# A change to a kernel

A Trainium2 kernel in raw Bass. Each change is traced through the code before it is run; then its result is given, and at the end why.

## The inputs

From the reference program:

~~~python
D_MODEL = 1024
BATCH = 1
SEQ = 256
DEPTH = 2
DEC_BATCH = 8
DEC_SEQ = 1
PAST_LEN = 2048
PAGE_SIZE = 128
N_EVEN = (DEPTH + 1) // 2
N_ODD = DEPTH // 2
MIX_WIDTH = D_MODEL
HG_HEADS = 4
HG_DK = 128
HG_DV = MIX_WIDTH // 2 // HG_HEADS
GLA_HEADS = 4
GLA_DV = MIX_WIDTH // 2 // GLA_HEADS
GLA_DK = GLA_DV // 2
GLA_RANK = 16
GLA_GATE_NORM = 16.0
ML_HEADS = 4
ML_DV = MIX_WIDTH // ML_HEADS
ML_DK = ML_DV // 2
CONV_W = 4
ML_QK = 2 * ML_HEADS * ML_DK
D_FF_DENSE = 2816
D_FF_EXPERT = 3584
N_EXPERTS = 8
TOP_K = 2
CHUNK = 64
EPS = 1e-5
ALPHA = (2.0 * DEPTH) ** 0.25
BETA = (8.0 * DEPTH) ** -0.25
EVEN_WIDTHS = (HG_HEADS * HG_DK, HG_HEADS * HG_DK, HG_HEADS * HG_DV, HG_HEADS * HG_DV,
               GLA_HEADS * GLA_DK, GLA_HEADS * GLA_DK, GLA_HEADS * GLA_DV, GLA_HEADS * GLA_DV,
               GLA_RANK)
EVEN_IN = (2 * HG_HEADS * HG_DK + 2 * HG_HEADS * HG_DV + 2 * GLA_HEADS * GLA_DK
           + 2 * GLA_HEADS * GLA_DV + GLA_RANK)
F32 = jnp.float32
~~~

The reference program's inputs, by name, type and shape:

~~~text
x_prompt: float32 [1, 256, 1024]
x_sample: float32 [8, 1, 1024]
state_hgrn: float32 [1, 8, 4, 128, 128]
state_gla: float32 [1, 8, 4, 64, 128]
state_mlstm_C: float32 [1, 8, 4, 128, 256]
state_mlstm_n: float32 [1, 8, 4, 128]
state_mlstm_m: float32 [1, 8, 4]
state_mlstm_conv: float32 [1, 8, 3, 1024]
w_in_even: float32 [1, 1024, 3600]
hg_lower_bounds: float32 [2, 512]
w_gk: float32 [1, 16, 256]
b_gk: float32 [1, 256]
gn_hg: float32 [1, 128]
gn_gla: float32 [1, 128]
w_out_even: float32 [1, 1024, 1024]
w1_dense: float32 [1, 1024, 2816]
w3_dense: float32 [1, 1024, 2816]
w2_dense: float32 [1, 2816, 1024]
w_in_odd: float32 [1, 1024, 3080]
b_gate_odd: float32 [1, 8]
conv_w: float32 [1, 4, 1024]
conv_b: float32 [1, 1024]
hn_w: float32 [1, 1024]
w_out_odd: float32 [1, 1024, 1024]
w_router: float32 [1, 1024, 8]
w1_moe: float32 [1, 8, 1024, 3584]
w3_moe: float32 [1, 8, 1024, 3584]
w2_moe: float32 [1, 8, 3584, 1024]
ln1_g: float32 [2, 1024]
ln1_b: float32 [2, 1024]
ln2_g: float32 [2, 1024]
ln2_b: float32 [2, 1024]
~~~

## The kernel

This version passes the check below. Parts that the changes do not touch are left out, as marked.

~~~python
import concourse.bass as bass
from concourse import mybir
from contextlib import ExitStack
import numpy as np
F32 = mybir.dt.float32
F32R = mybir.dt.float32r
I32 = mybir.dt.int32
U32 = mybir.dt.uint32
ALU = mybir.AluOpType
ACT = mybir.ActivationFunctionType
AX = mybir.AxisListType
P = 128
D = 1024
KD = D // P
NP_ = 256
NS = 8
N = NP_ + NS
# ... lines 18 to 30 left out
MH = 4
MDV = 256
ML_SCALE = 128 ** -0.5
# ... lines 34 to 59 left out
SAMPLES_BEHIND = [[], [0, 1], [2, 3], [4, 5], [6, 7]]
PAIRS = len(SAMPLES_BEHIND) - 1
# ... lines 62 to 75 left out
def bc(ap, shape):
    return ap.to_broadcast(list(shape))
def decoder_step(nc, A):
    ctx = ExitStack()
    with ctx:
        def sb(name, shape, dt=F32):
            return ctx.enter_context(nc.sbuf_tensor(name, shape, dt))
        def sem(name):
            return ctx.enter_context(nc.semaphore(name))
# ... lines 85 to 101 left out
        SQ = sb("SQ", [P, KD, N])
# ... lines 103 to 112 left out
        def vec_(n, i=0, w=1):
            a = VEC[n][0] + i
            return vec[:, a:a + w]
        ident, ones = con_("ident"), con_("ones")
        eps, one = con_("eps"), con_("one")
        cur = [0]
        def region(cols, rows=P):
            a = cur[0]
            cur[0] += cols
            assert cur[0] <= ARENA, cur[0]
            return arena[0:rows, a:a + cols]
# ... lines 124 to 134 left out
        S = region(KT * P).rearrange("p (j n) -> p j n", j=KT)
# ... lines 136 to 154 left out
        qk = region(KD * N).rearrange("p (j n) -> p j n", j=KD)
# ... lines 156 to 163 left out
        Cout = region(MH * 257).rearrange("p (h n) -> p h n", h=MH)
        acol = region(2 * MH).rearrange("p (s h) -> p s h", s=2)
# ... lines 166 to 172 stand in the diff
        bcrow = region(NP_ + 3 * NS, MH)
# ... lines 174 to 180 stand in the diff
        xtok = region(3 * D).rearrange("p (t n) -> p t n", t=3)
        sE = region(BLK)
# ... lines 183 to 207 left out
        state0_loaded, state1_loaded, conv_loaded = sem("state0_loaded"), sem("state1_loaded"), sem("conv_loaded")
        psum_ready = sem("psum_ready")
        bank_free = [sem(f"bank_free{b}") for b in range(8)]
        act_own, dve_own, pool_own = sem("act_own"), sem("dve_own"), sem("pool_own")
# ... lines 212 to 225 left out
        u_ready, conv_done, qk_ready, v1_ready, og_ready = (sem("u_ready"), sem("conv_done"), sem("qk_ready"),
                                                            sem("v1_ready"), sem("og_ready"))
        lgi_ready, lga_ready, lgl_ready, rows_ready, exprow_ready = (sem("lgi_ready"), sem("lga_ready"), sem("lgl_ready"),
                                                                     sem("rows_ready"), sem("exprow_ready"))
# ... lines 230 to 236 stand in the diff
                                                                         sem("sel_ready"), sem("jobs_ready"), sem("more_ready"))
        racc_ready = sem("racc_ready")
# ... lines 239 to 261 left out
        jobs = ["gr"] + [("z", i) for i in range(4)] + [("glag", 0), ("glag", 1)] + [("z", i) for i in range(4, 28)]
        jobs += [("kt", m) for m in range(KT // 2)] + [("vt", m) for m in range(HV // 2)] + [("vst", 0), ("vst", 1)]
        jobs += [("sc", 0), ("sc", 1), ("u0", 0), ("u1", 0), ("sc", 2), ("sc", 3), ("o", 0),
                 ("u0", 1), ("u1", 1)]
        for c in range(1, NC + 1):
            if c < NC - 1:
                jobs += [("u0", c + 1), ("u1", c + 1)]
            if c < NC:
                jobs += [("o", c)]
            for b in SAMPLES_BEHIND[c]:
                jobs += [("vb0", b), ("vb1", b)]
            if c >= 2:
                jobs += [("os", c - 2)]
        jobs += [("os", NC - 1)] + [("ss", h) for h in range(HV)] + [("mix", 0, j) for j in range(KD)] + [("mean", 0), ("var", 0)]
# ... lines 276 to 282 stand in the diff
            if h < MH:
                jobs += [("kt1", h), ("sc1", h), ("en", h)]
            for b in SAMPLES_BEHIND[h]:
                jobs += [("wb", b, 0), ("wb", b, 1)]
            if h == 0:
# ... lines 288 to 300 stand in the diff
        J = {n: i for i, n in enumerate(jobs)}
        NJOB = len(jobs)
        assert len(J) == NJOB
# ... lines 304 to 307 left out
        tiles += [(LS[("w13", f)], i, (n, f)) for f in range(FD) for i, n in enumerate(("h1", "h3"))]
        TIN1 = len(tiles)
        tiles += [(LS[("w_in1", i - i % 3)], i % 3, ("y", i)) for i in range(24)]
        TOUT1 = len(tiles)
# ... lines 312 to 315 left out
        def wait_slot_used(eng, load):
            if load in last_tile:
                eng.wait_ge(low_ready, last_tile[load] + 1)
            else:
                eng.wait_ge(psum_ready, J[("mix", 1, load - LS[("w2", 0)])] + 1)
        def see(eng, name):
            eng.wait_ge(psum_ready, J[name] + 1)
            return bank[J[name] % 8]
        def freed(name):
            return bank_free[J[name] % 8]
        class Own:
            def __init__(self, eng, s):
                self.eng, self.s, self.n = eng, s, 0
            def settle(self, ins):
                ins.then_inc(self.s, 1)
                self.n += 1
                self.eng.wait_ge(self.s, self.n)
            def start(self, ins):
                ins.then_inc(self.s, 1)
                self.n += 1
            def wait(self):
                self.eng.wait_ge(self.s, self.n)
# ... lines 338 to 370 left out
        def _(pe):
            at = [0]
            def job(name):
                assert jobs[at[0]] == name, (jobs[at[0]], name)
                n = at[0]
                at[0] += 1
                if n >= 8:
                    pe.wait_ge(bank_free[n % 8], n // 8)
                return bank[n % 8]
            def done(ins):
                ins.then_inc(psum_ready, 1)
# ... lines 382 to 385 left out
            def product(out, lhs, rhs, k):
                for c in range(k):
                    mm = pe.matmul(out, lhs(c), rhs(c), start=(c == 0), stop=(c == k - 1))
                return mm
# ... lines 390 to 393 left out
            def projection(first, last, stage):
                for g in range(first, last):
                    out = job(tiles[g][2])[:, 0:N]
                    pe.wait_ge(low_ready, g + 1)
                    for c in range(KD):
                        if g == first:
                            pe.wait_ge(xl_ready, KD * stage + c + 1)
                        w = slice(c * P, (c + 1) * P)
                        mm = split_product(out, whi[:, g % NSPLIT, w], wlo[:, g % NSPLIT, w], Xh[:, c, :], Xl[:, c, :],
                                           c == 0, c == KD - 1)
                    done(mm)
# ... lines 405 to 511 left out
            def layernorm(n, squares=True):
# ... lines 513 to 516 left out
                for k in range(KD):
                    pe.wait_ge(r_ready, KD * n + k + 1)
                    mm = pe.matmul(out[:, 0:N], ones, R[:, k, :], start=(k == 0), stop=(k == KD - 1))
                mm.then_inc(psum_ready, 1)
                out = job(("var", n)) if n < 3 else bank[1]
                for k in range(KD):
                    pe.wait_ge(sq_ready, KD * n + k + 1)
                    mm = pe.matmul(out[:, 0:N], ones, SQ[:, k, :], start=(k == 0), stop=(k == KD - 1))
                mm.then_inc(psum_ready, 1)
            pe.wait_ge(y_ready, HV)
            projection(TOUT0, T13, 1)
            layernorm(0)
            pe.wait_ge(x_ready, KD)
            projection(T13, TIN1, 2)
            for j in range(KD):
# ... lines 532 to 536 left out
                    mm = pe.matmul(out[:, 0:N], w[:, f * P:(f + 1) * P], hT[:, f, :], start=(f == 0), stop=(f == FD - 1))
                done(mm)
            layernorm(1)
# ... lines 540 to 546 stand in the diff
                for i in range(4):
                    mm = pe.transpose(out[:, i * P:(i + 1) * P], v1[:, 2 * m + i // 2, (i % 2) * P:(i % 2 + 1) * P], ident)
                done(mm)
            for m in range(2):
                out = job(("vs1", m))
                for i in range(4):
                    mm = pe.transpose(out[0:NS, i * P:(i + 1) * P], v1[:, 4 * m + i, NP_:N], ident)
                done(mm)
            def spread_two(h):
                for b in SAMPLES_BEHIND[h]:
# ... lines 557 to 570 stand in the diff
                mm = pe.transpose(out[:, s * MH:(s + 1) * MH], rows[:, 0, s * P:(s + 1) * P], ident[0:MH, 0:MH])
            done(mm)
            pe.wait_ge(exprow_ready, 1)
            pe.wait_ge(qk_ready, KD)
            picks = [bc(ident[0:MH, h:h + 1], [MH, P]) for h in range(MH)]
# ... lines 576 to 578 left out
            done(mm)
            for h in range(2):
                done(pe.matmul(job(("bc", h))[:, 0:NP_], picks[h], bcrow[:, 0:NP_], start=True, stop=True))
            for h in range(MH):
                q, k = qk[:, h, :], qk[:, MH + h, :]
# ... lines 584 to 586 left out
                done(mm)
                out = job(("sc1", h))
                pe.matmul(out[:, 0:NP_], k[:, 0:P], q[:, 0:NP_], start=True, stop=True)
                done(pe.matmul(out[:, NP_:NP_ + P], k[:, P:NP_], q[:, P:NP_], start=True, stop=True))
                done(pe.matmul(job(("en", h))[:, 0:NP_], picks[h], enrow, start=True, stop=True))
# ... lines 592 to 598 stand in the diff
                pr = Pr[:, h % 2, :]
                out = job(("num", h))
                for v in range(2):
                    c0 = h * MDV + v * P
                    pe.matmul(out[:, v * NP_:(v + 1) * NP_], vtok[:, 0, c0:c0 + P], pr[:, 0:NP_], start=True, stop=False)
                    mm = pe.matmul(out[:, v * NP_ + P:(v + 1) * NP_], vtok[:, 1, c0:c0 + P], pr[:, NP_:NP_ + P],
                                   start=False, stop=True)
                done(mm)
# ... lines 607 to 614 stand in the diff
                    pe.matmul(out[:, 0:MDV], kw[:, h % 2, s, :], vtok[:, s, h * MDV:(h + 1) * MDV],
                              start=(s == 0), stop=(s == 1))
                for s in range(2):
                    mm = pe.matmul(out[:, MDV:MDV + 1], kw[:, h % 2, s, :], one, start=(s == 0), stop=(s == 1))
                done(mm)
# ... lines 620 to 627 stand in the diff
                done(product(job(("hm", h))[:, 0:N], lambda c: ones, lambda c: h1[:, 2 * h + c, :], 2))
            for h in range(MH):
                pe.wait_ge(hsq_ready, h + 1)
                done(product(job(("hv", h))[:, 0:N], lambda c: ones, lambda c: SQ[:, 2 * h + c, :], 2))
            pe.wait_ge(y1_ready, MH)
            projection(TOUT1, NT, 4)
            layernorm(2)
            pe.wait_ge(x_ready, 3 * KD)
            for t, (t0, n) in enumerate(TT):
                done(product(job(("lg", t))[0:n, 0:NE], lambda c: X[:, c, t0:t0 + n], lambda c: wrout[:, c, :], KD))
            for t, (t0, n) in enumerate(TT):
                for a in range(2):
# ... lines 640 to 642 left out
                    done(mm)
            pe.wait_ge(sel_ready, 1)
            out = job("rank")
            for t in range(3):
                for s in range(t + 1):
                    mm = pe.matmul(out[:, t * NE:(t + 1) * NE], con_("before") if s == t else ones, sel[:, s, :],
                                   start=(s == 0), stop=(s == t))
            done(mm)
            done(product(job("count")[:, 0:NE], lambda c: ones, lambda c: sel[:, c, :], 3))
# ... lines 652 to 736 left out
        def _(act):
# ... lines 738 to 748 left out
            def round_input(src, k):
                A_(Xh[:, k, :], src[:, k, :], ACT.Copy).then_inc(xh_ready, 1)
            def round_tile(g):
                load, part, _ = tiles[g]
                act.wait_ge(slot_loaded[load % RING], 16 * (load // RING + 1))
                if g >= NSPLIT:
                    act.wait_ge(psum_ready, J[tiles[g - NSPLIT][2]] + 1)
                A_(whi[:, g % NSPLIT, :], ring[:, load % RING, part * D:(part + 1) * D], ACT.Copy).then_inc(high_ready, 1)
# ... lines 757 to 764 left out
            def take(name, out, func, n=N, rows=P, **kw):
                return A_(out, see(act, name)[0:rows, 0:n], func, **kw)
            take("gr", gr_sb, ACT.Copy, rows=RANK).then_inc(freed("gr"), 1)
            act.wait_ge(freed("gr"), 1)
            act.nop().then_inc(gr_ready, 1)
            for h in range(HG):
                round_tile(h + NSPLIT)
                take(("z", h), g0[:, h, :], ACT.Sigmoid).then_inc(sig_ready, 1)
                take(("z", h), k0[:, h, :], ACT.Sigmoid, scale=-1.0).then_inc(freed(("z", h)), 1)
            for h in range(HG):
                round_tile(4 + h + NSPLIT)
                take(("z", 4 + h), q0[:, h, :], ACT.Silu).then_inc(freed(("z", 4 + h)), 1)
            for h in range(HV):
                round_tile(8 + h + NSPLIT)
                take(("z", 8 + h), gate0[:, h, :], ACT.Silu).then_inc(freed(("z", 8 + h)), 1)
# ... lines 780 to 784 left out
            A_(glt[:, 1], glt[:, 1], ACT.Ln, bias=one).then_inc(gla_l_ready, 1)
            for j in range(GPAIR):
                round_tile(16 + j + NSPLIT)
                take(("z", 16 + j), k0[:, HG + j, :], ACT.Copy).then_inc(freed(("z", 16 + j)), 1)
            for j in range(GPAIR):
# ... lines 790 to 794 left out
                own.wait()
                act.nop().then_inc(freed(("z", 18 + j)), 1)
            for h in range(HG):
                round_tile(20 + h + NSPLIT)
                take(("z", 20 + h), v0[:, h, :], ACT.Copy).then_inc(freed(("z", 20 + h)), 1)
# ... lines 800 to 805 left out
            own.wait()
# ... lines 807 to 809 left out
            for h in range(HG, HV):
                round_tile(20 + h + NSPLIT)
                take(("z", 20 + h), v0[:, h, :], ACT.Copy).then_inc(freed(("z", 20 + h)), 1)
            for h in range(HV):
                act.wait_ge(freed(("z", 20 + h)), J[("z", 20 + h)] // 8 + 1)
# ... lines 815 to 820 left out
            for m in range(HV // 2):
                act.wait_ge(freed(("vt", m)), J[("vt", m)] // 8 + 1)
                act.nop().then_inc(vtok_ready, 1)
            for m in range(2):
                take(("vst", m), vsh[:, m * 512:(m + 1) * 512], ACT.Copy, n=512, rows=NS).then_inc(vsh_ready, 1)
            for c in range(NC):
                own.start(A_(o0[:, :, c * CH:(c + 1) * CH], see(act, ("o", c))[:, :].rearrange("p (h t) -> p h t", h=HV),
                             ACT.Copy))
                own.wait()
                act.nop().then_inc(freed(("o", c)), 1)
            for g in range(PAIRS):
                own.start(A_(o0[:, :, NP_ + 2 * g:NP_ + 2 * g + 2],
                             see(act, ("os", g))[:, 0:HV * 2].rearrange("p (h t) -> p h t", h=HV), ACT.Copy))
                own.wait()
                act.nop().then_inc(freed(("os", g)), 1)
            act.nop().then_inc(o_ready, 1)
            for h in range(HV):
                A_(SQ[:, h, :], o0[:, h, :], ACT.Square).then_inc(osq_ready, 1)
            for h in range(HV):
                take(("ss", h), SQ[:, h, :], ACT.Ln, scale=1.0 / P, bias=eps).then_inc(freed(("ss", h)), 1)
            for h in range(HV):
                act.wait_ge(freed(("ss", h)), J[("ss", h)] // 8 + 1)
                A_(SQ[:, h, :], SQ[:, h, :], ACT.Exp, scale=-0.5).then_inc(rms_ready, 1)
# ... lines 844 to 848 left out
            def layernorm(n):
                for k in range(KD):
                    if k % 2 == 0:
                        act.wait_ge(centred, KD // 2 * n + k // 2 + 1)
                    A_(SQ[:, k, :], R[:, k, :], ACT.Square).then_inc(sq_ready, 1)
# ... lines 854 to 856 left out
                else:
                    act.wait_ge(psum_ready, NJOB + 2)
# ... lines 859 to 862 left out
                A_(nm[:], nm[:], ACT.Exp, scale=-0.5).then_inc(rstd_ready, 1)
                for k in range(KD):
                    act.wait_ge(scaled, KD * n + k + 1)
                    A_(X[:, k, :], R[:, k, :], ACT.Identity, bias=vec_(LN_OF[n][1], k)).then_inc(x_ready, 1)
                    if n < 2:
                        A_(Xh[:, k, :], R[:, k, :], ACT.Identity, bias=vec_(LN_OF[n][1], k)).then_inc(xh_ready, 1)
            layernorm(0)
            for f in range(FD):
# ... lines 871 to 873 left out
                act.nop().then_inc(freed(("h1", f)), 1)
# ... lines 875 to 883 left out
            act.dma_start(n0, A["n0"]).then_inc(conv_loaded, 16)
            act.wait_ge(vtok_ready, HV // 2)
            act.dma_start(state[:, 0:8192], A["state1"]).then_inc(state1_loaded, 16)
# ... lines 887 to 889 left out
            A_(rows[:, 2, :], rows[:, 2, :], ACT.Ln, bias=one[0:MH]).then_inc(lga_ready, 1)
            def silu_qk(i):
                act.wait_ge(conv_done, i + 1)
                A_(qk[:, i, :], uc[:, i % 2, :], ACT.Silu).then_inc(qk_ready, 1)
            for i in range(KD):
# ... lines 895 to 897 left out
                take(("y", i), up[:, i, 3:3 + NP_], ACT.Copy, n=NP_).then_inc(u_ready, 1)
                own.start(A_(us[:, i, 3, :], see(act, ("y", i))[:, NP_:N], ACT.Copy))
                act.wait_ge(u_ready, i + 1)
                own.wait()
                act.nop().then_inc(freed(("y", i)), 1)
            for i in range(KD):
# ... lines 904 to 907 left out
                own.wait()
# ... lines 909 to 920 left out
            own.start(A_(bcrow[:, NP_ + 2 * NS:NP_ + 3 * NS], rows[:, 4, NP_:N], ACT.Exp, scale=-1.0))
            own.wait()
            act.nop().then_inc(exprow_ready, 1)
            act.wait_ge(qk_ready, KD)
            for m in range(4):
                for s in range(2):
                    own.start(A_(vtok[:, s, 2 * m * P:(2 * m + 2) * P].rearrange("p (j n) -> p j n", j=2),
                                 see(act, ("vt1", m))[:, :].rearrange("p (j s n) -> p j s n", j=2, s=2)[:, :, s, :],
                                 ACT.Copy))
                own.wait()
                act.nop().then_inc(freed(("vt1", m)), 1)
                act.nop().then_inc(vtok1_ready, 1)
            for m in range(2):
                take(("vs1", m), vsh[:, m * 512:(m + 1) * 512], ACT.Copy, n=512, rows=NS).then_inc(vsh1_ready, 1)
            own.settle(take("acol", acol.rearrange("p s h -> p (s h)"), ACT.Copy, n=2 * MH))
            act.nop().then_inc(freed("acol"), 1)
            def decays(h):
                act.wait_ge(arg_ready, h + 1)
                if h >= 2:
                    act.wait_ge(kw_ready, h - 1)
                own.start(A_(Dk[:, h % 2, 0:NP_], arg[:, h % 2, 0:NP_], ACT.Exp, bias=acol[:, 0, h:h + 1]))
# ... lines 942 to 955 stand in the diff
                act.nop().then_inc(hsq_ready, 1)
            for h in range(MH):
                take(("hv", h), SQ[:, 2 * h, :], ACT.Ln, scale=1.0 / MDV, bias=eps).then_inc(freed(("hv", h)), 1)
            for h in range(MH):
                act.wait_ge(freed(("hv", h)), J[("hv", h)] // 8 + 1)
                A_(SQ[:, 2 * h, :], SQ[:, 2 * h, :], ACT.Exp, scale=-0.5).then_inc(hstd_ready, 1)
            for h in range(MH):
                act.wait_ge(y1_ready, h + 1)
                round_input(og, 2 * h)
                round_input(og, 2 * h + 1)
            for g in range(TOUT1 + NSPLIT, NT):
                round_tile(g)
            layernorm(2)
            act.wait_ge(stored1, 16 * 5)
            act.wait_ge(route1, 1)
            A_(w12[:, 0, :], w12[:, 0, :], ACT.Exp).then_inc(route2, 1)
            for t, (t0, n) in enumerate(TT):
                for a in range(2):
                    own.settle(take(("xt", t, a), xtok[0:n, t, a * 512:(a + 1) * 512], ACT.Copy, n=512, rows=n))
# ... lines 975 to 978 left out
            def take_gathered(j):
                for a in range(2):
                    act.wait_ge(xg_psum, j * 2 + (a + 1))
                    A_(xgh[:, 4 * a:4 * a + 4, :].rearrange("p k n -> p (k n)"), bank[6 + a], ACT.Copy)\
                        .then_inc(xgh_ready, 1)
            def round_granule(j, g):
# ... lines 985 to 988 left out
                A_(whi[:, g % NSPLIT, :], ring[:, s % RING, (g % 3) * D:(g % 3 + 1) * D], ACT.Copy).then_inc(whi_ready, 1)
            def expert(j, last=False):
                for g in range(NSPLIT, GPJ):
# ... lines 992 to 996 left out
                    if g in TURNED_AT:
                        b = TURNED_AT[g]
                        act.wait_ge(t_psum, j * NBLK + (b + 1))
                        A_(hTh[:, b % 2].rearrange("p f n -> p (f n)"), bank[TURN_BANK[b]], ACT.Copy).then_inc(hTh_ready, 1)
                act.wait_ge(gt_psum, j + 1)
                A_(GT, bank[3][:, 0:N], ACT.Copy).then_inc(gt_ready, 1)
# ... lines 1003 to 1005 left out
                A_(yE[:, 0:BLK], bank[4], ACT.Copy).then_inc(yE_ready, 1)
# ... lines 1007 to 1010 left out
                A_(yE[:, BLK:D], bank[5], ACT.Copy).then_inc(yE_ready, 1)
# ... lines 1012 to 1022 left out
        def _(dve):
# ... lines 1024 to 1038 left out
            V.tensor_tensor(lbt[:, 0, :], vec_("lb0", 0, HG), vec_("lb1", 0, HG), ALU.subtract).then_inc(lb_diff_ready, 1)
# ... lines 1040 to 1042 left out
            for h in range(HG):
                dve.wait_ge(sig_ready, h + 1)
                own.start(V.tensor_scalar(g0[:, h, :], g0[:, h, :], lbt[:, 2, h:h + 1], lbt[:, 1, h:h + 1], ALU.mult, ALU.add))
                dve.wait_ge(freed(("z", h)), J[("z", h)] // 8 + 1)
                own.start(V.tensor_scalar(k0[:, h, :], k0[:, h, :], lbt[:, 2, h:h + 1], None, ALU.mult))
                own.wait()
# ... lines 1049 to 1069 left out
            dve.wait_ge(freed(("z", 19)), J[("z", 19)] // 8 + 1)
# ... lines 1071 to 1077 left out
            own.wait()
# ... lines 1079 to 1081 left out
            for m in range(KT // 2):
                own.settle(V.tensor_copy(ktok0[:, 2 * m:2 * m + 2].rearrange("p j a n -> p (j a n)"), see(dve, ("kt", m))[:, :]))
                dve.nop().then_inc(freed(("kt", m)), 1)
                dve.wait_ge(freed(("kt", m)), J[("kt", m)] // 8 + 1)
# ... lines 1086 to 1096 left out
            def probabilities(c):
# ... lines 1098 to 1102 left out
                dve.wait_ge(freed(("sc", c)), J[("sc", c)] // 8 + 1)
# ... lines 1104 to 1106 left out
            def advance(c):
# ... lines 1108 to 1116 left out
                if c < NC - 1:
                    if c:
                        dve.wait_ge(psum_ready, J[("o", c)] + 1)
# ... lines 1120 to 1127 left out
            for c in range(1, NC + 1):
# ... lines 1129 to 1132 left out
                for b in SAMPLES_BEHIND[c]:
# ... lines 1134 to 1140 left out
                    own.wait()
                    for nme in ("vb0", "vb1"):
                        dve.nop().then_inc(freed((nme, b)), 1)
                    V.tensor_tensor(S0[:, :, b, :], S0[:, :, b, :], Tmp, ALU.add).then_inc(snew_ready, 1)
                    dve.wait_ge(snew_ready, b + 1)
            dve.wait_ge(o_ready, 1)
            dve.wait_ge(freed(("z", 15)), J[("z", 15)] // 8 + 1)
# ... lines 1148 to 1160 left out
            def residual(n):
                for k in range(KD):
                    for g in SPLIT_IN[n][k]:
                        rest_of_tiles(g, g + 1)
                    V.scalar_tensor_tensor(out=R[:, k, :], in0=X[:, k, :], scalar=ALPHA, in1=see(dve, ("mix", n, k))[:, 0:N],
                                           op0=ALU.mult, op1=ALU.add).then_inc(r_ready, 1)
                    dve.wait_ge(r_ready, KD * n + k + 1)
                    dve.nop().then_inc(freed(("mix", n, k)), 1)
            def layernorm(n):
                if n < 3:
                    out = see(dve, ("mean", n))
                else:
                    dve.wait_ge(psum_ready, NJOB + 1)
# ... lines 1174 to 1177 left out
                for i in range(KD // 2):
                    r = R[:, 2 * i:2 * i + 2, :]
                    V.tensor_tensor(r, r, bc(nm[:].unsqueeze(1), [P, 2, N]), ALU.add).then_inc(centred, 1)
# ... lines 1181 to 1193 left out
            for f in range(FD):
                dve.wait_ge(silu_ready, f + 1)
                V.tensor_tensor(hT[:, f, :], sil[:, f % 2, :], see(dve, ("h3", f))[:, 0:N], ALU.mult).then_inc(h_ready, 1)
# ... lines 1197 to 1202 left out
            own.start(V.tensor_scalar(rows[:, 0, :], see(dve, "gi")[0:MH, 0:N], bgate[:, 0:1], None, ALU.add))
            own.start(V.tensor_scalar(rows[:, 1, :], see(dve, "gf")[0:MH, 0:N], bgate[:, 1:2], None, ALU.add))
            own.start(V.memset(up[:, :, 0:3], 0.0))
            own.wait()
            dve.nop().then_inc(freed("gi"), 1)
            dve.nop().then_inc(freed("gf"), 1)
            dve.nop().then_inc(lgi_ready, 1)
            dve.wait_ge(conv_loaded, 32)
            for i in range(KD):
                rest_of_tiles(TIN1 + 2 * i + NSPLIT, TIN1 + 2 * i + 2 + NSPLIT)
                dve.wait_ge(freed(("y", i)), J[("y", i)] // 8 + 1)
                if i >= 2:
                    dve.wait_ge(qk_ready, i - 1)
                for r in range(4):
                    w = vec_(f"convw{r}", i)
                    for out, src in ((uc[:, i % 2, 0:NP_], up[:, i, r:r + NP_]), (uc[:, i % 2, NP_:N], us[:, i, r, :])):
                        if r == 0:
                            ins = V.tensor_scalar(out, src, w, vec_("convb", i), ALU.mult, ALU.add)
                        else:
                            ins = V.scalar_tensor_tensor(out=out, in0=src, scalar=w, in1=out, op0=ALU.mult, op1=ALU.add)
                        own.start(ins)
# ... lines 1224 to 1229 stand in the diff
            pr = slice(0, NP_)
            sm = slice(NP_, N)
            own.settle(V.tensor_tensor_scan(rows[:, 2, pr], bc(one[0:MH], [MH, NP_]), rows[:, 1, pr], 0.0, ALU.mult, ALU.add))
            own.settle(V.tensor_tensor(lm, rows[:, 1, sm], m0[:], ALU.add))
# ... lines 1234 to 1238 left out
            own.start(V.tensor_tensor(rows[:, 4, pr], rows[:, 2, pr], rows[:, 3, pr], ALU.add))
            own.start(V.tensor_scalar(bcrow[:, 0:NP_], rows[:, 3, pr], -1.0, None, ALU.mult))
            own.wait()
# ... lines 1242 to 1249 stand in the diff
                m = see(dve, ("bc", h))
                own.start(V.tensor_tensor(arg[:, a, 0:P], m[:, 0:P], neg, ALU.add))
                own.start(V.tensor_copy(arg[:, a, P:NP_], m[:, P:NP_]))
                own.start(V.tensor_tensor(arg[:, a, NP_:384], m[:, P:NP_], neg, ALU.add))
# ... lines 1254 to 1276 stand in the diff
            arguments(0)
            arguments(1)
# ... lines 1279 to 1285 stand in the diff
                dve.wait_ge(decay_ready, h + 1)
                if h >= 2:
                    dve.wait_ge(psum_ready, J[("C", h - 2)] + 1)
                kt = see(dve, ("kt1", h))
                own.start(V.tensor_scalar(kw[:, a, 0, :], kt[:, 0:P], Dk[:, a, NP_ - 1:NP_], None, ALU.mult))
                own.start(V.tensor_scalar(kw[:, a, 1, :], kt[:, P:2 * P], Dk[:, a, 383:384], None, ALU.mult))
                own.start(V.scalar_tensor_tensor(out=Pr[:, a, :], in0=see(dve, ("sc1", h))[:, 0:384], scalar=ML_SCALE,
                                                 in1=Dk[:, a, :], op0=ALU.mult, op1=ALU.mult))
                own.wait()
# ... lines 1295 to 1298 left out
                if h == 0:
                    qn = see(dve, "qn")[:, 0:MH * NS].rearrange("p (h b) -> p h b", h=MH)
                    own.settle(V.tensor_scalar(dens, qn, -1.0, None, ALU.mult))
# ... lines 1302 to 1309 stand in the diff
                own.settle(V.tensor_tensor(t1, t1, see(dve, ("en", h))[:, 0:NP_], ALU.max))
                own.settle(V.reciprocal(t2, t1))
                own.settle(V.tensor_tensor(h1[:, 2 * h:2 * h + 2, 0:NP_],
                                           see(dve, ("num", h))[:, :].rearrange("p (v n) -> p v n", v=2),
# ... lines 1314 to 1325 stand in the diff
                hh = h1[:, 2 * h:2 * h + 2, :]
                own.settle(V.tensor_tensor(hh, hh, bc(nm[:].unsqueeze(1), [P, 2, N]), ALU.add))
                dve.nop().then_inc(hc_ready, 1)
            dve.wait_ge(og_ready, 1)
            for h in range(MH):
                dve.wait_ge(hstd_ready, h + 1)
                for v in range(2):
                    own.settle(V.scalar_tensor_tensor(out=h1[:, 2 * h + v, :], in0=h1[:, 2 * h + v, :],
                                                      scalar=vec_("hn", 2 * h + v), in1=SQ[:, 2 * h, :],
                                                      op0=ALU.mult, op1=ALU.mult))
                own.settle(V.tensor_tensor(og[:, 2 * h:2 * h + 2, :], og[:, 2 * h:2 * h + 2, :],
                                           h1[:, 2 * h:2 * h + 2, :], ALU.mult))
                dve.nop().then_inc(y1_ready, 1)
                if h:
# ... lines 1340 to 1347 left out
            own.wait()
            for t, (t0, n) in enumerate(TT):
                own.settle(V.tensor_copy(L[0:n, t, :], see(dve, ("lg", t))[0:n, 0:NE]))
# ... lines 1351 to 1355 left out
            own.wait()
# ... lines 1357 to 1384 left out
            own.wait()
# ... lines 1386 to 1389 left out
            own.wait()
# ... lines 1391 to 1393 left out
            def selection(j):
                V.tensor_copy(crank.unsqueeze(2), jrank[:, :, bass.ds(j, 1)]).then_inc(racc_ready, 1)
                V.tensor_copy(cgate.unsqueeze(2), jgate[:, :, bass.ds(j, 1)]).then_inc(racc_ready, 1)
# ... lines 1397 to 1422 left out
            def expert(j, last=False):
# ... lines 1424 to 1443 left out
                for k in range(KD):
# ... lines 1445 to 1447 left out
                    V.tensor_tensor(R[:, k, :], R[:, k, :], bank[SCATTER_BANK[k]][:, 0:N], ALU.add).then_inc(sc_added, 1)
# ... lines 1449 to 1459 left out
        def _(pool):
            Pv = nc.gpsimd
            for j in range(GPAIR):
                Pv.memset(q0[GLA_DK:P, HG + 2 * j, :], 0.0).then_inc(q_zeroed, 1)
                Pv.memset(q0[0:GLA_DK, HG + 2 * j + 1, :], 0.0).then_inc(q_zeroed, 1)
# ... lines 1465 to 1468 left out
            for j in range(KT):
                Pv.tensor_tensor(S0[:, j], S0[:, j], bc(as0[:, j].unsqueeze(2), [P, NS, P]), ALU.mult).then_inc(pool_own, 1)
# ... lines 1471 to 1478 left out
            pool.wait_ge(freed(("y", KD - 1)), J[("y", KD - 1)] // 8 + 1)
            pool.wait_ge(conv_loaded, 32)
            with nc.allow_non_contiguous_dma(reason="three columns of each row"):
                pool.dma_start(A["o_convp"], up[:, :, NP_:NP_ + 3]).then_inc(stored1, 16)
                pool.dma_start(A["o_convs"], us[:, :, 1:4, :].rearrange("p j r b -> p j (r b)")).then_inc(stored1, 16)
                pool.wait_ge(rows_ready, 1)
# ... lines 1485 to 1496 stand in the diff
            pool.wait_ge(cnew_ready, NS)
            pool.dma_start(A["o_Cs"], state[:, 0:8192]).then_inc(stored, 16)
# ... lines 1499 to 1503 left out
_OUT = {
    "o_y": (P, KD, N), "o_state0p": (P, KT, P), "o_state0s": (P, KT * NS * P), "o_convp": (P, KD, 3),
    "o_convs": (P, KD, 3 * NS), "o_m": (MH, 1 + NS), "o_Cp": (P, MH, MDV + 1), "o_ns": (P, MH, NS),
    "o_Cs": (P, MH * NS * MDV),
# ... lines 1508 to 1599 left out
~~~

## The check

Each version is built for the chip and then run in the instruction-level simulator with its race detector on. The run must end, and the outputs must be finite and agree with the reference within bounds. A version can fail by a data race, a semaphore race, a deadlock, NaN or inf, wrong values, a read of memory that it has not written, or a refusal by the build. The simulator fills memory that was never written with NaN and refuses most reads of bytes that still belong to an earlier tile.

## Change 1, to the kernel above

~~~diff
--- before.py
+++ after.py
@@ -166,7 +166,8 @@
         fwb = region(MH * 3 * NS).rearrange("p (h w b) -> p h w b", h=MH, w=3)
         n0 = region(MH * NS).rearrange("p (h b) -> p h b", h=MH)
         ki = region(MH * NS).rearrange("p (h b) -> p h b", h=MH)
-        qns = region(MH * NS).rearrange("p (h b) -> p h b", h=MH)
+        qns = region(2 * MH * NS).rearrange("p (i h b) -> p i h b", i=2, h=MH)
+        kv = region(MH * 2 * NS).rearrange("p (h v b) -> p h v b", h=MH, v=2)
         qs = region(MH * NS).rearrange("p (h b) -> p h b", h=MH)
         dens = region(MH * NS).rearrange("p (h b) -> p h b", h=MH)
         rows = region(5 * N, MH).rearrange("p (i n) -> p i n", i=5)
@@ -174,7 +175,7 @@
         enrow = region(NP_, MH)
         lm = region(NS, MH)
         v1 = SQ
-        Tm1 = SQ[:, 0:4, 0:256]
+        kvb = [SQ[:, 0:4, 0:MDV], SQ[:, 4:8, 0:MDV]]
         Cs = state[:, 0:8192].rearrange("p (h b n) -> p h b n", h=MH, b=NS)
         h1 = R
         cur[0] = 0
@@ -230,7 +231,8 @@
         acol_ready, arg_ready, decay_ready, p1_ready = sem("acol_ready"), sem("arg_ready"), sem("decay_ready"), sem("p1_ready")
         kw_ready, h1_ready, vtok1_ready = sem("kw_ready"), sem("h1_ready"), sem("vtok1_ready")
         vsh1_ready, vs1_ready = sem("vsh1_ready"), sem("vs1_ready")
-        fwb_ready, qn_ready, cdec_ready, cnew_ready = sem("fwb_ready"), sem("qn_ready"), sem("cdec_ready"), sem("cnew_ready")
+        fwb_ready, qn_ready, kv_ready, cnew_ready = sem("fwb_ready"), sem("qn_ready"), sem("kv_ready"), sem("cnew_ready")
+        qs_ready = sem("qs_ready")
         cout_ready, hs_ready = sem("cout_ready"), sem("hs_ready")
         hc_ready, hsq_ready, hstd_ready, y1_ready = sem("hc_ready"), sem("hsq_ready"), sem("hstd_ready"), sem("y1_ready")
         xtok_ready, route1, route2, sel_ready, jobs_ready, more_ready = (sem("xtok_ready"), sem("route1"), sem("route2"),
@@ -276,7 +278,9 @@
         for f in range(FD):
             jobs += [("h1", f), ("h3", f)]
         jobs += [("mix", 1, j) for j in range(KD)] + [("mean", 1), ("var", 1)]
-        jobs += ["gi", "gf"] + [("y", i) for i in range(24)]
+        jobs += ["gi", "gf"] + [("y", i) for i in range(20)]
+        for g in range(PAIRS):
+            jobs += [("y", 20 + g), ("ns", g)]
         jobs += [("vt1", m) for m in range(4)] + [("vs1", 0), ("vs1", 1)] + ["acol"]
         jobs += ["fw", ("bc", 0), ("bc", 1)]
         for h in range(MH + 1):
@@ -288,13 +292,10 @@
                 jobs += ["qn"]
             if h < MH:
                 jobs += [("num", h), ("den", h)]
-            if h >= 2:
-                jobs += [("ns", h - 2)]
             if h < MH:
                 jobs += [("C", h)]
             if h + 2 < MH:
                 jobs += [("bc", h + 2)]
-        jobs += [("ns", MH - 1)]
         jobs += [("hm", h) for h in range(MH)] + [("hv", h) for h in range(MH)]
         jobs += [("mix", 2, j) for j in range(KD)] + [("mean", 2), ("var", 2)]
         jobs += [("lg", t) for t in range(3)] + [("xt", t, a) for t in range(3) for a in range(2)] + ["rank", "count"]
@@ -540,7 +541,17 @@
             pe.wait_ge(x_ready, 2 * KD)
             for i, nme in enumerate(["gi", "gf"]):
                 done(product(job(nme)[0:MH, 0:N], lambda c: wgate[:, c, i * MH:(i + 1) * MH], lambda c: X[:, c, :], KD))
-            projection(TIN1, TOUT1, 3)
+            projection(TIN1, TIN1 + 20, 3)
+            pe.wait_ge(state1_loaded, 16)
+            pe.wait_ge(qs_ready, 1)
+            for g in range(PAIRS):
+                projection(TIN1 + 20 + g, TIN1 + 21 + g, 3)
+                out = job(("ns", g))
+                for b in (2 * g, 2 * g + 1):
+                    for i in range(2 * MH):
+                        mm = pe.matmul(out[:, 2 * i + b % 2:2 * i + b % 2 + 1], Cs[:, i // 2, b, (i % 2) * P:(i % 2 + 1) * P],
+                                       qs[:, i // 2, b:b + 1], start=True, stop=True)
+                done(mm)
             for m in range(4):
                 pe.wait_ge(v1_ready, 2 * m + 2)
                 out = job(("vt1", m))
@@ -557,14 +568,6 @@
                     pe.wait_ge(vs1_ready, 2)
                     for i in range(2):
                         spread(job(("wb", b, i)), b, lambda v: v[:, i * 512:(i + 1) * 512])
-            def sample_numerators(g):
-                out = job(("ns", g))
-                for b in (2 * g, 2 * g + 1):
-                    pe.wait_ge(cnew_ready, b + 1)
-                    for i in range(2 * MH):
-                        mm = pe.matmul(out[:, 2 * i + b % 2:2 * i + b % 2 + 1], Cs[:, i // 2, b, (i % 2) * P:(i % 2 + 1) * P],
-                                       qs[:, i // 2, b:b + 1], start=True, stop=True)
-                done(mm)
             pe.wait_ge(rows_ready, 1)
             out = job("acol")
             for s in range(2):
@@ -592,7 +595,7 @@
                 spread_two(h)
                 if h == 0:
                     pe.wait_ge(qn_ready, 1)
-                    done(pe.matmul(job("qn")[:, 0:MH * NS], ones, qns, start=True, stop=True))
+                    done(pe.matmul(job("qn")[:, 0:2 * MH * NS], ones, qns, start=True, stop=True))
                 pe.wait_ge(p1_ready, h + 1)
                 if h == 0:
                     pe.wait_ge(vtok1_ready, 4)
@@ -607,8 +610,6 @@
                 out = job(("den", h))
                 pe.matmul(out[:, 0:NP_], ones, pr[:, 0:NP_], start=True, stop=False)
                 done(pe.matmul(out[:, P:NP_], ones, pr[:, NP_:NP_ + P], start=False, stop=True))
-                if h >= 2:
-                    sample_numerators(h - 2)
                 pe.wait_ge(kw_ready, h + 1)
                 out = job(("C", h))
                 for s in range(2):
@@ -620,8 +621,6 @@
                 if h + 2 < MH:
                     done(pe.matmul(job(("bc", h + 2))[:, 0:NP_], picks[h + 2], bcrow[:, 0:NP_], start=True, stop=True))
             spread_two(MH)
-            sample_numerators(PAIRS - 2)
-            sample_numerators(PAIRS - 1)
             pe.wait_ge(h1_ready, MH)
             pe.wait_ge(hs_ready, 1)
             for h in range(MH):
@@ -942,14 +941,28 @@
                 own.start(A_(Dk[:, h % 2, NP_:384], arg[:, h % 2, NP_:384], ACT.Exp, bias=acol[:, 1, h:h + 1]))
                 own.wait()
                 act.nop().then_inc(decay_ready, 1)
+            def outer_products(h):
+                for b in SAMPLES_BEHIND[h]:
+                    if b >= 2:
+                        act.wait_ge(cnew_ready, b - 1)
+                    for i in range(2):
+                        wb = see(act, ("wb", b, i))
+                        for n in range(2):
+                            own.start(A_(kvb[b % 2][:, 2 * i + n, :], wb[:, n * MDV:(n + 1) * MDV], ACT.Copy,
+                                         scale=ki[:, 2 * i + n, b:b + 1]))
+                        own.wait()
+                        act.nop().then_inc(freed(("wb", b, i)), 1)
+                    act.nop().then_inc(kv_ready, 1)
             decays(0)
             decays(1)
             for h in range(MH):
+                outer_products(h)
                 own.settle(take(("C", h), Cout[:, h, :], ACT.Copy, n=257))
                 act.nop().then_inc(freed(("C", h)), 1)
                 act.nop().then_inc(cout_ready, 1)
                 if h + 2 < MH:
                     decays(h + 2)
+            outer_products(MH)
             act.wait_ge(hc_ready, 4)
             for h in range(MH):
                 own.settle(A_(SQ[:, 2 * h:2 * h + 2, :], h1[:, 2 * h:2 * h + 2, :], ACT.Square))
@@ -1224,6 +1237,9 @@
                     own.wait()
                 dve.nop().then_inc(conv_done, 1)
             rest_of_tiles(TIN1 + 2 * KD + NSPLIT, TIN1 + 2 * KD + NSPLIT + 2)
+            dve.wait_ge(qk_ready, MH)
+            V.tensor_scalar(qs, qk[:, 0:MH, NP_:N], ML_SCALE, None, ALU.mult).then_inc(qs_ready, 1)
+            dve.wait_ge(qs_ready, 1)
             own.settle(V.tensor_scalar(rows[:, 3, :], rows[:, 1, :], 0.0, None, ALU.min))
             dve.wait_ge(lga_ready, 1)
             own.settle(V.tensor_tensor(rows[:, 1, :], rows[:, 3, :], rows[:, 2, :], ALU.subtract))
@@ -1242,8 +1258,13 @@
             dve.nop().then_inc(rows_ready, 1)
             dve.nop().then_inc(lgl_ready, 1)
             rest_of_tiles(TIN1 + 2 * KD + NSPLIT + 2, TOUT1 + NSPLIT)
+            for g in range(PAIRS):
+                ns = see(dve, ("ns", g))[:, 0:MH * 4].rearrange("p (h v b) -> p h v b", h=MH, v=2)
+                for v in range(2):
+                    own.start(V.tensor_copy(h1[:, v:KD:2, NP_ + 2 * g:NP_ + 2 * g + 2], ns[:, :, v, :]))
+                own.wait()
+                dve.nop().then_inc(freed(("ns", g)), 1)
             dve.wait_ge(qk_ready, KD)
-            own.start(V.tensor_scalar(qs, qk[:, 0:MH, NP_:N], ML_SCALE, None, ALU.mult))
             split_values("vs1", vsh1_ready, vs1_ready)
             def arguments(h):
                 a, neg = h % 2, con_("neg")
@@ -1254,23 +1275,6 @@
                 own.wait()
                 dve.nop().then_inc(freed(("bc", h)), 1)
                 dve.nop().then_inc(arg_ready, 1)
-            def update_samples(h):
-                for b in SAMPLES_BEHIND[h]:
-                    dve.wait_ge(cdec_ready, 1)
-                    for i in range(2):
-                        own.settle(V.tensor_tensor(Tm1[:, 2 * i:2 * i + 2, :],
-                                                   see(dve, ("wb", b, i))[:, :].rearrange("p (h n) -> p h n", h=2),
-                                                   bc(ki[:, 2 * i:2 * i + 2, b:b + 1], [P, 2, MDV]), ALU.mult))
-                        dve.nop().then_inc(freed(("wb", b, i)), 1)
-                    V.tensor_tensor(Cs[:, :, b, :], Cs[:, :, b, :], Tm1, ALU.add).then_inc(cnew_ready, 1)
-                    dve.wait_ge(cnew_ready, b + 1)
-            def divide_samples(g):
-                ns = see(dve, ("ns", g))[:, 0:MH * 4].rearrange("p (h v b) -> p h v b", h=MH, v=2)
-                for v in range(2):
-                    own.start(V.tensor_tensor(h1[:, v:KD:2, NP_ + 2 * g:NP_ + 2 * g + 2], ns[:, :, v, :],
-                                              dens[:, :, 2 * g:2 * g + 2], ALU.mult))
-                own.wait()
-                dve.nop().then_inc(freed(("ns", g)), 1)
             own.settle(V.tensor_copy(fwb.rearrange("p h w b -> p (h w b)"), see(dve, "fw")[:, 0:MH * 3 * NS]))
             dve.nop().then_inc(freed("fw"), 1)
             dve.nop().then_inc(fwb_ready, 1)
@@ -1279,7 +1283,9 @@
             own.settle(V.tensor_tensor(ki, qk[:, MH:2 * MH, NP_:N], fwb[:, :, 0, :], ALU.mult))
             own.settle(V.tensor_tensor(n0, n0, fwb[:, :, 1, :], ALU.mult))
             own.settle(V.tensor_tensor(n0, n0, ki, ALU.add))
-            own.settle(V.tensor_tensor(qns, n0, qs, ALU.mult))
+            own.start(V.tensor_tensor(qns[:, 0], n0, qs, ALU.mult))
+            own.start(V.tensor_tensor(qns[:, 1], ki, qs, ALU.mult))
+            own.wait()
             dve.nop().then_inc(qn_ready, 1)
             for h in range(MH):
                 a = h % 2
@@ -1302,8 +1308,16 @@
                     own.settle(V.tensor_tensor(dens, dens, qn, ALU.max))
                     own.settle(V.tensor_tensor(dens, dens, fwb[:, :, 2, :], ALU.max))
                     own.settle(V.reciprocal(dens, dens))
+                    def over_v(t):
+                        return bc(t.unsqueeze(2), [P, MH, 2, NS])
+                    hs = h1[:, :, NP_:N].rearrange("p (h v) b -> p h v b", v=2)
+                    kq = see(dve, "qn")[:, MH * NS:2 * MH * NS].rearrange("p (h b) -> p h b", h=MH)
+                    own.start(V.tensor_tensor(kv, v1[:, :, NP_:N].rearrange("p (h v) b -> p h v b", v=2), over_v(kq), ALU.mult))
+                    own.settle(V.tensor_tensor(hs, hs, over_v(fwb[:, :, 1, :]), ALU.mult))
                     dve.nop().then_inc(freed("qn"), 1)
-                update_samples(h)
+                    own.settle(V.tensor_tensor(hs, hs, kv, ALU.add))
+                    own.settle(V.tensor_tensor(hs, hs, over_v(dens), ALU.mult))
+                    dve.nop().then_inc(hs_ready, 1)
                 t1, t2 = arg[:, a, 0:NP_], nm[:, 0:NP_]
                 own.settle(V.tensor_scalar(t1, see(dve, ("den", h))[:, 0:NP_], -1.0, None, ALU.mult))
                 own.settle(V.tensor_tensor(t1, t1, see(dve, ("den", h))[:, 0:NP_], ALU.max))
@@ -1314,12 +1328,6 @@
                                            bc(t2.unsqueeze(1), [P, 2, NP_]), ALU.mult))
                 for s_ in (freed(("den", h)), freed(("en", h)), freed(("num", h)), h1_ready):
                     dve.nop().then_inc(s_, 1)
-                if h >= 2:
-                    divide_samples(h - 2)
-            update_samples(MH)
-            divide_samples(PAIRS - 2)
-            divide_samples(PAIRS - 1)
-            dve.nop().then_inc(hs_ready, 1)
             for h in range(MH):
                 own.settle(V.tensor_scalar(nm[:], see(dve, ("hm", h))[:, 0:N], -1.0 / MDV, None, ALU.mult))
                 dve.nop().then_inc(freed(("hm", h)), 1)
@@ -1485,12 +1493,15 @@
                 pool.dma_start(A["o_m"], rows[:, 4, NP_ - 1:N]).then_inc(stored1, 16)
             pool.wait_ge(state1_loaded, 16)
             pool.wait_ge(fwb_ready, 1)
+            pool.wait_ge(psum_ready, J[("ns", PAIRS - 1)] + 1)
             for h in range(MH):
                 Pv.tensor_tensor(Cs[:, h], Cs[:, h], bc(fwb[:, h, 1, :].unsqueeze(2), [P, NS, MDV]), ALU.mult)\
                     .then_inc(pool_own, 1)
                 n += 1
             pool.wait_ge(pool_own, n)
-            pool.nop().then_inc(cdec_ready, 1)
+            for b in range(NS):
+                pool.wait_ge(kv_ready, b + 1)
+                Pv.tensor_tensor(Cs[:, :, b, :], Cs[:, :, b, :], kvb[b % 2], ALU.add).then_inc(cnew_ready, 1)
             pool.wait_ge(cout_ready, MH)
             pool.dma_start(A["o_Cp"], Cout).then_inc(stored1, 16)
             pool.dma_start(A["o_ns"], n0).then_inc(stored1, 16)
~~~

### Trace

1. The hunks, in order.
- Regions: `qns` grows from 32 to 64 columns and `kv` adds 64, so 96 fp32 columns (384 B) per partition.
- `Tm1` is replaced by `kvb`, two views of SQ: chunks 0:4 and chunks 4:8, columns 0:256.
- Semaphores: `cdec_ready` goes; `kv_ready` and `qs_ready` come.
- Job list: `("ns", g)` moves from the head loop to right after `("y", 20+g)`, which shifts the banks of later jobs.
- PE: numerators are read from `Cs` during the last four projections; `qn` is 64 wide; `sample_numerators` goes.
- ACT: new `outer_products`, writing `kvb`.
- DVE: `qs` is formed earlier, ns is copied raw into `h1`, `update_samples` and `divide_samples` go, and the samples are finished at h == 0.
- Pool: waits for ns(3), scales `Cs`, then performs the eight adds and increments `cnew_ready`.

2. Space. The growth is 384 B; `ARENA` is left out, so the total cannot be formed.

3. Does the early `qs` stall? PE finishes y0..y19, then waits `qs_ready`. DVE first runs the conv loop, whose i = 7 trip waits `qk_ready` 6, so the new wait for `MH` = 4 is already met. The tile work before it reaches TIN1+17+NSPLIT, for which ACT's `round_tile` needs psum of y17; PE issues up to y19 without `qs`. Where ACT calls `silu_qk` is left out, but the printed lines show no cycle.

4. Banks around ns. The jobs y20, ns0, y21, ns1, y22, ns2, y23, ns3 are eight in a row, so y23 reuses no ns bank. DVE drains ns after `rest_of_tiles(..., TOUT1 + NSPLIT)`, whose last tile needs y23. PE reaches y23 without ns0 being freed. vt1(1) takes ns0's bank and simply waits for the copy. No cycle.

5. What does ns read? `Cs` follows `pe.wait_ge(state1_loaded, 16)` and `qs` follows `qs_ready`. Pool's scaling could overwrite `Cs` too soon, but `pool.wait_ge(psum_ready, J[("ns", PAIRS - 1)] + 1)` closes that. The copy into `h1` (R) follows PE's wait on `x_ready` 2*KD, and the projection waits `xl_ready`, so layernorm(1)'s reads of R are behind it.

6. Banks in the head loop, numbered from kt1(0) = 0. h=0: kt1 0, sc1 1, en 2, qn 3, num 4, den 5, C 6, bc2 7. h=1: kt1 8, sc1 9, en 10, wb(0,*) 11-12, wb(1,*) 13-14, num 15, den 16, C 17, bc3 18. wb(0,0) reuses qn's bank, freed by DVE at h=0. wb(1,1) reuses C0's, freed by ACT. h=2: kt1 19 reuses wb(0,0), freed in ACT's `outer_products(1)`; wb(3,1) 25 reuses C1; num 26 reuses bc3. h=3: kt1 29 reuses en(2), sc1 30 reuses wb(2,0), num 36 reuses C2. Last: wb(6,0) 39 reuses en(3), wb(6,1) 40 reuses wb(4,0). ACT takes outer(1), C1, decays(3), outer(2), C2, outer(3), C3, outer(4), which matches PE's order. The line calling `arguments` for heads 2 and 3 is left out, but its bc jobs stand where they did up to h=1, and no new cycle appears.

7. The operands of `outer_products`. `ki` is read first at b = 0, after ACT has taken C0. PE issued C0 after `kw_ready` 1, which DVE gives after `ki` is settled. The `[P, 1]` scale is a per-partition pointer operand, which the Trainium skill (ScalarE: Activation LUTs) allows. `wb` half i holds heads 2i and 2i+1, 256 columns each, which matches `2 * i + n`. `kvb` overlays v1 columns 0:256; the vt1 and vs1 transposes were taken by ACT earlier, so PE's reads are finished.

8. The sample arithmetic. Is C_new·q preserved? Raw ns times `fwb[..1..]`, plus v times sum(ki*qs), then times `dens`: the same sum expanded. `kv` reads `v1[:, :, NP_:N]`, columns 256:264, outside `kvb`'s 0:256. v1 is ordered through PE's transposes before qn. `kq` lies at columns 32:64 of qn, inside the 64 written, and the bank is freed after both readers of it. Both `qns` halves are awaited before `qn_ready`. The DVE instruction has one PSUM tensor input (`kq`), as required. PE's `hs_ready` wait is satisfied at h=0 by the new nop. This closes.

9. `kvb` hand-off, ACT to Pool and back. First trips: b=0 writes slot 0 and b=1 writes slot 1 with no wait. b=2 waits `cnew_ready` 1, meaning add 0 is done. b=5 waits 4, meaning add 3 is done. Last trips: b=6 waits 5 (add 4 done), b=7 waits 6 (add 5 done). Pool waits `kv_ready` b+1 before each add. Reuse between samples is sound. `Cs` scaling precedes the adds through `pool.wait_ge(pool_own, n)`.

10. Who waits for adds 6 and 7? After `outer_products(MH)` ACT runs `act.wait_ge(hc_ready, 4)` and then `A_(SQ[:, 2 * h:2 * h + 2, :], h1[...], ACT.Square)`. h=0 writes SQ chunks 0:2, h=1 chunks 2:4: exactly `kvb[0]`, which Pool's add of b=6 reads. h=2 and h=3 write chunks 4:8, `kvb[1]`, read by the add of b=7. ACT's greatest `cnew_ready` wait was 6, while completion of those adds is counts 7 and 8.

11. Can `hc_ready` bring the order indirectly? DVE gives it after each `("hm", h)`. PE's hm jobs wait `h1_ready`, `hs_ready` and banks 43..46, last used by wb(5,1), num3, den3 and C3. wb(5,1) is freed by ACT after a wait of `cnew_ready` 4 only. DVE no longer touches `cnew_ready`: the removed `dve.wait_ge(cnew_ready, b + 1)` and the `hs_ready` after `update_samples(MH)` formerly put all eight updates before Square. The only other printed wait for `NS` is Pool's own, before storing `o_Cs`. The Square lines stand in full in the diff, without another wait. The chain therefore holds no edge from the last two Pool reads to ACT's writes.

12. Weighing. Deadlock, arithmetic and early-read suspicions closed on the printed lines. What remains is a write-after-read on SQ between Pool's adds of samples 6 and 7 and ACT's squares, absent from the ordering on every schedule whether or not the timings overlap. A race detector should name it; wrong values in `o_Cs` would be the consequence if it struck. The forecast is a data race.

Verdict before the run: it fails with a data race (chance of passing: 8 in 100).

### Result

The version failed with a data race.

~~~text
RaceCondition: Single-core race (core 0)
WRITE(SQ) without proper synchronization with prior op READ(SQ) which is Pool instruction #31, but this WRITE is only synchronized with Pool instructions through #30.
Prior Instruction I-11276 :  PL TensorTensor wait:S[kv_ready]>=7 out=[dt.float32@state_set+1536:[[8256, 128], [2048, 4], [1, 256]]] in=[dt.float32@state_set+1536:[[8256, 128], [2048, 4], [1, 256]], dt.float32@SQ_set:[[2112, 128], [264, 4], [1, 256]]] op=AluOpType.add  update:S[cnew_ready]++1
Current Instruction I-7862 : ACT Activation wait:S[hc_ready]>=4 out=[dt.float32@SQ_set:[[2112, 128], [1, 528]]] in=[dt.float32@R_set:[[2112, 128], [1, 528]], 0, 1, 0] func=ActivationFunctionType.Square  update:S[act_own]++1
~~~

## Trying a fix

Steps 10 and 11 found this fault. The message's Pool #31, waiting `kv_ready` 7, is the add of b=6; ACT's Square, knowing Pool through #30, overwrites `kvb[0]`. ACT must await all `NS` adds before squaring, which also covers b=7 and `kvb[1]`.

~~~diff
--- before.py
+++ after.py
@@ -964,4 +964,5 @@
                     decays(h + 2)
             outer_products(MH)
+            act.wait_ge(cnew_ready, NS)
             act.wait_ge(hc_ready, 4)
             for h in range(MH):
~~~

Each of the eight adds raises `cnew_ready` once, so the wait for `NS` puts every Pool read of SQ before the first Square. ACT has already given all eight `kv_ready` counts, so Pool needs nothing further from ACT and no cycle arises. No space is added. The remaining risk is a hidden fault in left-out lines, such as a later overlay of the enlarged arena regions; it weighs little. Chance of passing: 88 in 100.

The patched version passed the check.

The run confirms the added wait; the patched version was not run on a chip. It cures the fault, and the early numerators and Pool's adds all stay. It gives up the overlap of Pool's last add with the squares of h = 0 and 1, for which `cnew_ready` 7 would do. Another place is inside the Square loop, with 7 before h = 0 and 8 before h = 2; that was not tried.

## Why change 1 failed

The rule is the message's: a write must be ordered behind the prior read. Before the change DVE both wrote and read `Tm1`, with its own waits after each write and each update, and gave `hs_ready` after its last update.

A chip is exposed too: the Trainium skill (Trainium Architecture — The Big Picture) calls unsynced access to the same memory by parallel engines a real hazard. Squares read as `kvb` would corrupt `o_Cs`; whether the timings meet is not run.

The trace in hindsight. The forecast was right. Steps 10 and 11 decided it, and both hold. Step 3 rested on the unseen place of the `silu_qk` calls, step 5 on the left-out producer of `xl_ready`, step 6 on the unseen `arguments` call, and step 7 on the left-out `kw_ready` increment. Step 12 therefore says too much when it has the deadlock and early-read suspicions closed on the printed lines. The patched version keeps the early numerators, raw copy, sample algebra and bank order, so in the simulator those doubts are settled. The message names only sample 6; the like fault of `kvb[1]` with the squares of h = 2 and 3 is covered by the same wait in the patched version.

To carry over. When work on a shared scratch buffer moves to another engine with a two-slot hand-off, check the last two reads separately: the in-loop wait stops two short, so the buffer's next writer, when it is on another engine than those reads, must be ordered behind the last read of each slot that it overwrites, by a wait of its own or through another chain of waits. Check also what ordering the removed `dve.wait_ge(cnew_ready, b + 1)` had carried to that writer through `hs_ready`.
